# A change to a kernel

A Trainium2 kernel in raw Bass. Each change is traced through the code before it is run; then its result is given, and at the end why.

## The inputs

From the reference program:

~~~python
D_MODEL = 1024
BATCH = 1
SEQ = 512
DEPTH = 2
DEC_BATCH = 8
DEC_SEQ = 8
PAST_LEN = 256
PAGE_SIZE = 128
N_A = DEPTH // 2
N_B = DEPTH - N_A
D_INNER = D_MODEL
CONV_W = 31
N_HEADS = 16
HEAD_DIM = 64
KV_HEADS = 4
GROUP = N_HEADS // KV_HEADS
KV_DIM = KV_HEADS * HEAD_DIM
N_BRANCH = 3
L_CMP = 32
CMP_STRIDE = 16
CMP_HID = 256
L_SLC = 64
N_SEL = 16
WINDOW = 512
Q_BLK = 128
NUM_BUCKETS = 32
MAX_DISTANCE = 128
MAX_EXACT = NUM_BUCKETS // 2
Q_WIDTH = N_HEADS * HEAD_DIM
B_IN = Q_WIDTH + N_BRANCH * Q_WIDTH + N_BRANCH * N_HEADS
EPS = 1e-6
NEG = -1e30
BIG = 1e9
kernel_name = 'yoco_conformer_nsa_decode_step'
_drawn_inputs = setup_inputs
def setup_inputs(seed: int = 0) -> dict:
    key = jax.random.key(seed)
    k = jax.random.split(key, 26)
    n_pages = PAST_LEN // PAGE_SIZE
    n_pool = (DEC_BATCH * n_pages * 5) // 4
    w_keep = min(WINDOW, PAST_LEN)
    def nrm(kk, shape, s):
        return jax.random.normal(kk, shape, jnp.float32) * s
    def gain(kk, shape):
        return 1.0 + nrm(kk, shape, 0.05)
    page_table = jax.random.permutation(k[0], n_pool)[:DEC_BATCH * n_pages]
    page_table = page_table.reshape(DEC_BATCH, n_pages).astype(jnp.int32)
    return {
        'x_prompt': nrm(k[1], (BATCH, SEQ, D_MODEL), 1.0),
        'x_sample': nrm(k[2], (DEC_BATCH, DEC_SEQ, D_MODEL), 1.0),
        'state_conv': nrm(k[3], (N_A, DEC_BATCH, CONV_W - 1, D_INNER), 0.5),
        'cache_cmp': nrm(k[4], (n_pool, PAGE_SIZE, 2, KV_HEADS, HEAD_DIM), 1.0),
        'cache_slc': nrm(k[5], (n_pool, PAGE_SIZE, 2, KV_HEADS, HEAD_DIM), 1.0),
        'state_win': nrm(k[6], (DEC_BATCH, w_keep, 2, KV_HEADS, HEAD_DIM), 1.0),
        'page_table': page_table,
        'rel_bias': nrm(k[7], (NUM_BUCKETS, N_HEADS), 0.5),
        'a_norm_pre': gain(k[8], (N_A, D_MODEL)),
        'a_w_in': nrm(k[9], (N_A, D_MODEL, 3 * D_INNER), D_MODEL ** -0.5),
        'a_conv_w': nrm(k[10], (N_A, CONV_W, D_INNER), CONV_W ** -0.5),
        'a_conv_b': nrm(k[11], (N_A, D_INNER), 0.02),
        'a_ln_g': gain(k[12], (N_A, D_INNER)),
        'a_ln_b': nrm(k[13], (N_A, D_INNER), 0.02),
        'a_w_out': nrm(k[14], (N_A, D_INNER, D_MODEL), D_INNER ** -0.5),
        'a_norm_post': gain(k[15], (N_A, D_MODEL)),
        'kv_norm': gain(k[16], (D_MODEL,)),
        'w_kv': nrm(k[17], (D_MODEL, 2 * N_BRANCH * KV_DIM), D_MODEL ** -0.5),
        'cmp_pe': nrm(k[18], (2, L_CMP, HEAD_DIM), 0.1),
        'cmp_w1': nrm(k[19], (2, L_CMP * HEAD_DIM, CMP_HID), (L_CMP * HEAD_DIM) ** -0.5),
        'cmp_w2': nrm(k[20], (2, CMP_HID, HEAD_DIM), CMP_HID ** -0.5),
        'b_norm_pre': gain(k[21], (N_B, D_MODEL)),
        'b_w_in': nrm(k[22], (N_B, D_MODEL, B_IN), D_MODEL ** -0.5),
        'b_w_out': nrm(k[23], (N_B, Q_WIDTH, D_MODEL), Q_WIDTH ** -0.5),
        'b_norm_post': gain(k[24], (N_B, D_MODEL)),
    }
def setup_inputs(seed=0):
    import zlib
    import numpy as np
    out = dict(_drawn_inputs(seed))
    spreads = {}
    factors = {'a_ln_b': 2.758}
    for name, (base, spread) in spreads.items():
        noise = np.random.default_rng([zlib.crc32(name.encode()), seed]).standard_normal(out[name].shape)
        drawn = base * np.exp(spread * noise) if base else spread * noise
        out[name] = __import__('jax').numpy.asarray(drawn.astype(out[name].dtype))
    for name, factor in factors.items():
        out[name] = (out[name] * factor).astype(out[name].dtype)
    return out
~~~

## The kernel

This version passes the check below. Parts that the changes do not touch are left out, as marked.

~~~python
import math
from contextlib import ExitStack
import numpy as np
import concourse.bass as bass
from concourse import mybir
F32 = mybir.dt.float32
F32R = mybir.dt.float32r
I32 = mybir.dt.int32
ALU = mybir.AluOpType
ACT = mybir.ActivationFunctionType
AX = mybir.AxisListType
P = 128
D = 1024
KD = D // P
SEQ = 512
DB, DS = 8, 8
NS = DB * DS
NT = SEQ + NS
HT = NT // 2
# ... lines 20 to 23 left out
CONV = W_ON + 1
H, HD, KV, G = 16, 64, 4, 4
# ... lines 26 to 34 left out
QSCALE = -(HD ** -0.5)
# ... lines 36 to 46 left out
def build(nc, I, O):
    ctx = ExitStack()
    with ctx:
        R_RING, R_H, R_C, R_Z, R_F, R_X, R_G = 0, 12288, 16896, 21504, 26112, 32880, 38000
# ... lines 51 to 55 left out
        psum = ctx.enter_context(nc.psum_tensor("psum", [P, 8 * 512], F32))
# ... lines 57 to 60 left out
        def at(off, *dims, p0=0, p1=P):
# ... lines 62 to 66 left out
            return v.rearrange(f"p ({' '.join(names)}) -> p {' '.join(names)}",
                               **{c: d for c, d in zip(names[1:], dims[1:])})
        def over(name, off, *dims, dtype=F32R):
# ... lines 70 to 72 left out
            return v.rearrange(f"p ({' '.join(names)}) -> p {' '.join(names)}",
                               **{c: d for c, d in zip(names[1:], dims[1:])})
        def pb(b, *dims, p0=0, p1=P):
            n = int(np.prod(dims))
            v = psum[p0:p1, b * 512:b * 512 + n]
            if len(dims) == 1:
                return v
            names = "abcdef"[:len(dims)]
            return v.rearrange(f"p ({' '.join(names)}) -> p {' '.join(names)}",
                               **{c: d for c, d in zip(names[1:], dims[1:])})
        def halves(b):
            return pb(b, 2, 512)[:, :, 0:HT]
# ... lines 85 to 123 left out
        u_hi = over("u_hi", R_X, KD, NT)
        u_lo = over("u_lo", R_C, KD, NT)
# ... lines 126 to 166 left out
        q_hi = over("q_hi", R_H, 2, SEQ)
        q_lo = over("q_lo", R_H + 1024, 2, SEQ)
        vcbd_hi = over("vcbd_hi", R_H + 2048, 2, P)
        vcbd_lo = over("vcbd_lo", R_H + 4096, 2, P)
        q_full = at(R_H + 2560, SEQ)
# ... lines 172 to 228 left out
        S = {n: sem(n) for n in """
# ... lines 230 to 237 left out
            qk_hi qk_lo wg_in gate_mm gate_ready gate_tr gR_ready gate_out gS_in
            tile_mm zb_ready silu_ready bs_in bsc_ready
            e2_ready s_done l_ready cmin_ready exp_done den_ready pn_ready
# ... lines 241 to 295 left out
        for c in range(4):
            parts = []
            for p in range(2):
                for half in range(2):
                    r = p * 512 + half * 256
                    parts.append((I["b_w_out"][0][r:r + 256, c * CH:(c + 1) * CH].rearrange("(g d) n -> d g n", d=HD),
                                  ("out", p, half)))
            chunks.append(parts)
        def kv_at(c, t):
            return 2 * (5 * (c // 2) + t) + c % 2
        PARTS = (((0, 0, 0, 8), (0, 1, 0, 4)), ((0, 1, 4, 8), (1, 0, 0, 8)), ((2, 0, 0, 8), (1, 1, 0, 8)),
                 ((2, 1, 0, 8), (3, 0, 0, 4)), ((3, 0, 4, 8), (3, 1, 0, 8)))
        def tile_parts(n):
            if n >= 5 * KD:
                return (None, None)
            first = AHEAD + 4 * (n // 5)
            return [(first + i, hf, range(lo, hi)) if first + i < N_TILES else None for i, hf, lo, hi in PARTS[n % 5]]
        order = [part[:2] for n in range(5 * KD) for part in tile_parts(n) if part and part[2][-1] == KD - 1]
        half_done = {half: AHEAD + 1 + p for p, half in enumerate(order)}
        def tile_done(i):
            return i + 1 if i < AHEAD else half_done[i, 1]
        def tiles_over(n):
            return [part[0] for part in (tile_parts(n) if n >= 0 else ()) if part and part[1] and part[2][-1] == KD - 1]
        QK_FIRST = 7
        def q_low(m, hf):
            return QK_FIRST + 4 * (m - 1) + (4 if hf else 1)
        def bank_read(half):
# ... lines 323 to 329 stand in the diff
        for n in range(4):
            last_use[C_OA + n] = ("o_mm", o_done(TT - 1))
        for n in range(6):
            last_use[C_KV + n] = ("kv_mm", 5 * (n // 2) + 5)
        for i in range(N_TILES):
            last_use[C_Q + i] = ("tile_mm", tile_done(i))
        place = {}
        for c in range(len(chunks)):
            if C_Q <= c < C_OB or c < C_OA:
                i = (c - C_Q if c >= C_Q else c) % TRING
                place[c] = (D * i, D, slot_in[i])
            else:
                i = (4, 5, 0, 1, 2, 3)[c - C_KV] if C_KV <= c < C_Q else c % RING if c < C_KV else c - C_OB
                place[c] = (2 * D * i, 2 * D, w_in[i])
        waited = {}
        def frees(c):
            lo, n, _ = place[c]
            need = {}
            if lo < (TRING + HRING) * D and TRING * D < lo + n:
                need = {"tile_mm": tile_done(N_TILES - 1)} if c >= C_OB else {"proj_a": C_OA}
            for b in range(c):
                if place[b][0] < lo + n and lo < place[b][0] + place[b][1]:
                    name, count = last_use[b]
                    need[name] = max(count, need.get(name, 0))
# ... lines 354 to 369 left out
        for c, parts in enumerate(chunks):
            into = place[c][2]
            totals[into] = totals.get(into, 0) + 16 * len(parts)
# ... lines 373 to 375 left out
        ROW_GROUPS = [slice(0, P), slice(P, 2 * P), slice(2 * P, HT), slice(HT, 3 * P), slice(3 * P, 4 * P), slice(4 * P, NT)]
# ... lines 377 to 381 left out
        UPM = 1 + 2 * 2 * 4
        steps = []
        for m in range(KD):
            steps.append((m, 0, (None,), [UPM * m]))
            for br in (1, 2):
                for pair in range(2):
                    u = UPM * m + 1 + 8 * (br - 1) + 4 * pair
                    steps.append((m, br, ((3, 0), (2, 1))[pair], [u, u + 1, u + 2, u + 3]))
        N_STEPS, N_ITEMS = len(steps), sum(len(st[2]) for st in steps)
        N_UNITS = UPM * KD
        items_to = [0]
        for st in steps:
            items_to.append(items_to[-1] + len(st[2]))
        pt_by, bank_freed, n_a, n_d = {}, {}, 0, 0
        last_in = {}
        for m, br, qs, us in steps:
            for k, u in enumerate(us):
                if br and k % 2 == 0:
                    n_a += 1
                    pt_by[u] = ("pt_a", n_a)
                else:
                    n_d += 1
                    pt_by[u] = ("pt_d", n_d)
# ... lines 405 to 410 stand in the diff
            lo = SEQ * k if k < 2 else 2 * SEQ + 256 * (k - 2)
            return tile[:, lo:lo + P * (i + 1)]
        def stat(n):
            return 8 + 4 * (n % 2)
        KV_OUT = 16 * (2 * 5 + 2 * 2 + 2)
        SUMS = CONV * KD + KD - 1
        halves_at = {w: range(2 * w, 2 * w + 2) if w < 4 else range(w + 4, w + 5) for w in range(20)}
        norm_at = {0: 0, 4: 1, 12: 2, 19: 3}
        block = ctx.enter_context(nc.Block())
        @block.sync
        def _(sp):
            for t in range(TT):
                src = I["x_prompt"][0, t * P:(t + 1) * P, :] if t < 4 else I["x_sample"].rearrange("b t d -> (b t) d")
                sp.dma_start(x_first[0:rows(t), t], src).then_inc(x_in[t], 16)
            def tables(m):
                if m < 2:
                    sp.wait_ge(S["bias_out"], 64)
                    sp.wait_ge(S["cp_mm"], 4)
                else:
                    sp.wait_ge(S["e2_ready"], m - 1)
                    sp.wait_ge(S["l_ready"], UPM * (m - 1))
                for half in range(2):
                    h = 8 * (m // 4) + 4 * half + m % 4
# ... lines 434 to 449 left out
            for c, parts in enumerate(chunks):
                for m in tables_at.get(c, ()):
                    tables(m)
                for name, count in frees(c):
                    sp.wait_ge(S[name], count)
                for src, how in parts:
# ... lines 456 to 552 left out
        def _(pool):
# ... lines 554 to 623 left out
            for n in range(N_STEPS + 2):
                if n < N_STEPS:
                    m, br, qs, us = steps[n]
# ... lines 627 to 643 left out
                if n >= 2 and n % 5 in (4, 1):
                    m, br = steps[n - 2][:2]
# ... lines 646 to 649 left out
            for n in range(2 * DB):
# ... lines 651 to 653 left out
                else:
                    pool.wait_ge(S["l_ready"], N_UNITS)
                pool.tensor_copy(kts[:, n % 2, :, PAST:KS], kt_new[:, br, :, DS * b:DS * b + DS]).then_inc(S["kts_new"], 1)
        @block.scalar
        def _(act):
            def copy(out, in_, scale=1.0):
                return nc.scalar.activation(out, in_, ACT.Copy, scale=scale)
# ... lines 661 to 675 left out
            def first_hi(g):
                act.wait_ge(S["h_ready"], g + 1)
                here = ROW_GROUPS[g]
                copy(h_hi[:, :, here], h_whole[:, :, here]).then_inc(S["hh_ready"], 1)
# ... lines 680 to 746 left out
            def tap_products(m, lo, hi):
                for i in range(lo, hi):
# ... lines 749 to 753 left out
                    elif (W_OFF - 1) * m + i > 2:
# ... lines 755 to 800 left out
            def out_weight_hi(c):
# ... lines 802 to 804 left out
                elif c == 3:
# ... lines 806 to 815 left out
            def normed_silu(m, here):
                nc.scalar.activation(conv[:, m, here], conv[:, m, here], ACT.Silu, scale=vecT[:, m, W + 2:W + 3],
# ... lines 818 to 833 left out
            def kv_rows_hi(t):
                act.wait_ge(S["hu_ready"], 2 * (t + 1))
                act.wait_ge(S["o_mm"], o_done(t))
                here = slice(t * P, t * P + rows(t))
                if t == TT - 1:
                    act.wait_ge(S["x1_out"], 16 * TT)
                copy(kvh_hi[:, :, here] if t < TT - 1 else kvh_pair[:, :, 0:NS], kvh_whole[:, :, here]).then_inc(S["hh_ready"], 1)
            def kv_weight_hi(c):
# ... lines 842 to 844 left out
                elif c < 2:
# ... lines 846 to 897 left out
            for n in range(3 * TT):
# ... lines 899 to 906 left out
                if n == 2 * TT:
                    act.wait_ge(S["kv_mm"], 2 * TT)
                    for m in range(KD - 1):
                        copy(u_hi[:, m], uT[:, m]).then_inc(S["uh_ready"], 1)
# ... lines 911 to 929 left out
                for kind in range(2):
                    here = slice(0, NS)
                    if br == 0:
# ... lines 933 to 936 left out
                        act.dma_start(O["cmp_sample"][:, :, kind].rearrange("b t k d -> (b t) (k d)"),
                                      cmp_rows_s[here, kind * CH:(kind + 1) * CH]).then_inc(S["kv_out"], 16)
# ... lines 939 to 942 left out
                    if br == 1:
                        act.dma_start(O["slc_sample"][:, :, kind].rearrange("b t k d -> (b t) (k d)"), R[here, 0, 4]).then_inc(S["kv_out"], 16)
            act.wait_ge(S["kv_mm"], 3 * TT)
            copy(u_hi[:, KD - 1], uT[:, KD - 1]).then_inc(S["uh_ready"], 1)
# ... lines 947 to 967 left out
            copy(q_full[:, 0:HT], pb(0, HT), QSCALE)
            copy(q_hi[:, 0, 0:HT], pb(0, HT), QSCALE).then_inc(S["qk_hi"], 1)
            copy(q_full[:, HT:SEQ], pb(1, SEQ - HT), QSCALE)
            copy(q_hi[:, 0, HT:SEQ], pb(1, SEQ - HT), QSCALE).then_inc(S["qk_hi"], 1)
            copy(q_first, pb(1, HT)[:, SEQ - HT:HT], QSCALE).then_inc(S["qk_hi"], 1)
            split_hi(4)
            act.wait_ge(S["kt_ready"], 2 * TT)
            for br in range(2):
                copy(kt_hi[:, br], kt[:, br]).then_inc(S["qk_hi"], 1)
            act.wait_ge(S["gate_mm"], 1)
            nc.scalar.activation(gateT[0:48].rearrange("p (a n) -> p a n", a=2), halves(6)[0:48], ACT.Sigmoid).then_inc(S["gate_ready"], 1)
            act.wait_ge(S["gate_ready"], 1)
            copy(gate_tb[0:48], gateT[0:48, SEQ:NT].rearrange("r (b t) -> r t b", b=DB)).then_inc(S["gate_ready"], 1)
            act.wait_ge(S["gate_ready"], 2)
            act.dma_start(gate_dram, gate_tb[0:48].rearrange("r t b -> r (t b)")).then_inc(S["gate_out"], 16)
            split_hi(5)
            compress_p_silu(1, 0)
            act.wait_ge(S["bd_ready"], 8)
            copy(vcbd_hi, vcbd).then_inc(S["qk_hi"], 1)
            act.wait_ge(S["gate_out"], 16)
            for br in range(NBR):
                act.dma_start(gS[:, br], bass.AP(gate_dram.tensor, br * H * NS, [[DB, P], [1, DB]])).then_inc(S["gS_in"], 16)
            def z_copy(n, b0):
                m, br = n // NBR, n % NBR
                act.wait_ge(S["tile_mm"], n + 2)
                if m >= 2:
                    act.wait_ge(S["y_mul"], 3 * (m - 2) + br + 1)
                lo, hi = pb(b0, HT), pb(b0 + 1, HT)
# ... lines 996 to 1006 stand in the diff
                    copy(sz[:, br, m % 2, HT:SEQ], bank[:, 0:SEQ - HT]).then_inc(S["zb_ready"], 1)
                    copy(szs[:, br, m], bank[:, SEQ - HT:HT]).then_inc(S["zb_ready"], 1)
            def silu(z):
                nc.scalar.activation(z, z, ACT.Silu).then_inc(S["silu_ready"], 1)
            def z_silu(m):
                act.wait_ge(S["zb_ready"], 3 * min(NBR * m + 5, NBR * KD))
                silu(sz[:, 2, m % 2])
                silu(szs[:, 2, m])
                if m + 1 < KD:
                    silu(sz[:, 0:2, (m + 1) % 2])
                    silu(szs[:, 0:2, m + 1])
            act.wait_ge(S["x1_out"], 16 * TT)
            act.wait_ge(S["cp_mm"], 4)
            act.wait_ge(S["kv_out"], KV_OUT)
            for n in range(2):
                z_copy(n, 2 - 2 * n)
            split_hi(6)
            act.wait_ge(S["zb_ready"], 6)
            silu(sz[:, 0:2, 0])
            silu(szs[:, 0:2, 0])
            def pt_copy(n, k):
                br, qs, us = steps[n][1:]
                if not br:
                    return
                act.wait_ge(S["t_done"], us[k] + 1)
# ... lines 1032 to 1054 stand in the diff
                        nc.scalar.activation(L, L, ACT.Exp, scale=-1.0).then_inc(S["exp_done"], 1)
                    else:
                        if n >= 2:
                            act.wait_ge(S["den_ready"], n - 1)
                        for j, u in enumerate(us):
                            act.wait_ge(S["l_ready"], u + 1)
                            L = unit_at(l_step[:, n % 2], j, qs[j // 2])
# ... lines 1062 to 1077 stand in the diff
                for i in ended:
                    if i + HRING < N_TILES:
                        split_hi(i + HRING + 1)
                if n % 5 == 4:
                    z_silu(n // 5)
            def last_square(t):
                r = rows(t)
                act.wait_ge(S["fo_mm"], t + 1)
                if t:
                    act.wait_ge(S["sq_a"], TT + t)
                else:
                    act.wait_ge(S["t_done"], N_UNITS)
                nc.scalar.activation(junk_c[0:r], pb(4 + 2 * (t % 2), D, p1=r), ACT.Square, accum_out=ss[0:r, t:t + 1]).then_inc(S["sq_a"], 1)
            def last_root(t):
                r = rows(t)
                act.wait_ge(S["ms_a"], TT + t + 1)
                nc.scalar.activation(sd[0:r, t:t + 1], ms[0:r, t:t + 1], ACT.Sqrt).then_inc(S["sd_a"], 1)
            def last_out(t):
                act.wait_ge(S["fy"], t + 1)
                act.dma_start(O["y_prompt"][0, t * P:(t + 1) * P], y_out[:, t % 2]).then_inc(fy_out[t % 2], 16)
            act.wait_ge(S["cmin_ready"], KD + 1)
            L = l_sb[:, 0, 0:480]
            nc.scalar.activation(L, L, ACT.Exp, scale=-1.0).then_inc(S["exp_done"], 1)
            for n in range(2 * DB + 7):
                if n < 2 * DB:
# ... lines 1103 to 1105 left out
                    act.wait_ge(S["l_ready"], N_UNITS)
# ... lines 1107 to 1133 left out
        def _(dve):
# ... lines 1135 to 1142 left out
            def first_lo(g):
                dve.wait_ge(S["hh_ready"], g + 1)
                here = ROW_GROUPS[g]
                V.tensor_tensor(out=h_lo[:, :, here], in0=h_whole[:, :, here], in1=h_hi[:, :, here], op=ALU.subtract).then_inc(S["hl_ready"], 1)
# ... lines 1147 to 1156 left out
            def first_turn(g):
                here = ROW_GROUPS[g]
                t = here.start // P
                lo, hi = here.start - t * P, here.stop - t * P
                dve.wait_ge(S["tr_a"], t + 1)
                V.tensor_tensor(out=h_whole[:, :, here], in0=pb(4 + 2 * (t % 2), KD, P)[:, :, lo:hi], in1=gain(0, hi - lo),
# ... lines 1163 to 1200 left out
            for m in range(KD):
# ... lines 1202 to 1204 left out
                V.tensor_tensor(out=glu_p[:, m, W - 1:W - 1 + HT], in0=a[:, 0:HT], in1=g[:, 0:HT], op=ALU.mult).then_inc(S["glu_ready"], 1)
                V.tensor_tensor(out=glu_p[:, m, W - 1 + HT:W - 1 + SEQ], in0=a[:, 512:512 + SEQ - HT], in1=g[:, HT:SEQ],
                                op=ALU.mult).then_inc(S["glu_ready"], 1)
                V.tensor_tensor(out=glu_s[:, m, :, W - 1:W - 1 + DS],
                                in0=a[:, 512 + SEQ - HT:512 + HT].rearrange("p (b t) -> p b t", b=DB),
                                in1=g[:, SEQ:NT].rearrange("p (b t) -> p b t", b=DB), op=ALU.mult).then_inc(S["glu_ready"], 1)
                dve.wait_ge(S["glu_ready"], 3 * (m + 1))
                before = CONV * m
                if m:
                    dve.wait_ge(S["conv_step"], before)
                bias = vecT[:, m, W + 1:W + 2]
                for w in range(W_ON):
# ... lines 1217 to 1219 left out
                    else:
                        dve.wait_ge(S["conv_step"], before + w)
# ... lines 1222 to 1225 left out
                dve.wait_ge(S["conv_step"], before + W_ON)
# ... lines 1227 to 1269 left out
            def out_rows_lo(t):
                dve.wait_ge(S["hh_ready"], len(ROW_GROUPS) + (1 if t < 4 else 3))
                here = slice(t * P, t * P + rows(t))
                V.tensor_tensor(out=y_lo[:, :, here], in0=y_whole[:, :, here], in1=y_hi[:, :, here], op=ALU.subtract).then_inc(S["hl_ready"], 1)
# ... lines 1274 to 1304 left out
            def kv_rows_lo(t):
                dve.wait_ge(S["hh_ready"], len(ROW_GROUPS) + (t + 3 if t else 2))
                here = slice(t * P, t * P + rows(t))
                hi, lo = (kvh_hi[:, :, here], kvh_lo[:, :, here]) if t < TT - 1 else (kvh_pair[:, :, 0:NS], kvh_pair[:, :, NS:2 * NS])
                V.tensor_tensor(out=lo, in0=kvh_whole[:, :, here], in1=hi, op=ALU.subtract).then_inc(S["hl_ready"], 1)
# ... lines 1310 to 1395 left out
            def u_rest(m):
                dve.wait_ge(S["uh_ready"], m + 1)
                V.tensor_tensor(out=u_lo[:, m], in0=uT[:, m], in1=u_hi[:, m], op=ALU.subtract).then_inc(S["ul_ready"], 1)
# ... lines 1399 to 1415 left out
            def q_rest(out, src, hi):
                V.scalar_tensor_tensor(out=out, in0=src, scalar=QSCALE, in1=hi, op0=ALU.mult, op1=ALU.subtract).then_inc(S["qk_lo"], 1)
            dve.wait_ge(S["qk_hi"], 3)
            q_rest(q_lo[:, 0, 0:HT], pb(0, HT), q_hi[:, 0, 0:HT])
            q_rest(q_lo[:, 0, HT:SEQ], pb(1, SEQ - HT), q_hi[:, 0, HT:SEQ])
            split_lo(4)
            dve.wait_ge(S["qk_hi"], 5)
            for br in range(2):
                V.tensor_tensor(out=kt_lo[:, br], in0=kt[:, br], in1=kt_hi[:, br], op=ALU.subtract).then_inc(S["qk_lo"], 1)
            split_lo(5)
            dve.wait_ge(S["bs_in"], 16)
            dve.wait_ge(S["zeroes"], ZEROED["bias"])
            for kv in range(KV):
                V.tensor_copy(bsc[32 * kv:32 * kv + 32, NCS * kv:NCS * (kv + 1)],
                              bs[32 * kv:32 * kv + 32, 31:31 + 16 * (NCS - 1) + 1:16]).then_inc(S["bsc_ready"], 1)
            dve.wait_ge(S["gate_tr"], 1)
            V.tensor_copy(gR, pb(7, 4, 48)).then_inc(S["gR_ready"], 1)
            dve.wait_ge(S["gR_ready"], 1)
            for i in range(4):
                V.tensor_copy(gRr[:, i], gR[:, 3 - i, 0:H]).then_inc(S["gR_ready"], 1)
            dve.wait_ge(S["gR_ready"], 5)
            dve.wait_ge(S["qk_hi"], 6)
            V.tensor_tensor(out=vcbd_lo, in0=vcbd, in1=vcbd_hi, op=ALU.subtract).then_inc(S["qk_lo"], 1)
            dve.wait_ge(S["zeroes"], ZEROED["queries"])
            def q_samples(m, src, scale):
                p, g = m // 4, m % 4
                for half in range(2):
                    lo = HD * half
                    V.tensor_scalar(qbd[lo:lo + HD, :, p, 32 * half + DS * g:32 * half + DS * g + DS],
# ... lines 1445 to 1459 stand in the diff
            dve.wait_ge(S["late"], 16 * (2 + 2 * DB))
            dve.wait_ge(S["gate_out"], 16)
            def pt_copy(n, k):
                br, qs, us = steps[n][1:]
                width = P * (qs[k // 2] + 1) if br else SEQ
                dve.wait_ge(S["t_done"], us[k] + 1)
                dve.wait_ge(S["pv_done"], items_to[n])
                if not br:
                    link(dve, V.tensor_copy(pc_hi, pb(4, SEQ)))
                    V.tensor_tensor(out=pc_lo, in0=pb(4, SEQ), in1=pc_hi, op=ALU.subtract).then_inc(S["pt_d"], 1)
                    return
                V.tensor_copy(unit_at(pt_step, k, width // P - 1), pb(4 + k % 2, width)).then_inc(S["pt_d"], 1)
            for n in range(N_STEPS + 2):
                if n < N_STEPS:
                    m, br, qs, us = steps[n]
                    u = us[0]
                    if n >= 2:
                        dve.wait_ge(S["t_done"], units_to(n - 2))
                    if br == 0:
                        dve.wait_ge(tb_in[m % 2], 32 * (m // 2 + 1))
                        if m:
                            dve.wait_ge(S["l_ready"], UPM * (m - 1) + 1)
# ... lines 1482 to 1488 left out
                        ins.then_inc(S["l_ready"], 1)
                        dve.wait_ge(S["l_ready"], u + 1)
# ... lines 1491 to 1495 left out
                    else:
                        if n >= 2:
                            dve.wait_ge(S["exp_done"], units_to(n - 2))
                        for j, u in enumerate(us):
# ... lines 1500 to 1502 left out
                            V.tensor_tensor_reduce(unit_at(l_step[:, n % 2], j, i), pb(u % 4, P * (i + 1)),
                                                   tb[:, m % 2, half, 384 - P * i:SEQ], 1.0, 3 * BIG, ALU.add, ALU.min,
                                                   mn[:, k:k + 1]).then_inc(S["l_ready"], 1)
                if n >= 2 and n % 5 in (2, 4, 1):
                    m, br = steps[n - 2][:2]
# ... lines 1508 to 1512 left out
                            dve.wait_ge(S["y_add"], prev)
                    V.tensor_tensor(out=y_tmp if br else yT[:, m, 0:SEQ], in0=pb(6, SEQ), in1=sz[:, br, m % 2], op=ALU.mult).then_inc(S["y_mul"], 1)
                if 1 <= n <= N_STEPS:
                    pt_copy(n - 1, 1 if steps[n - 1][1] else 0)
                if n < N_STEPS:
                    m, br, qs, us = steps[n]
                    dve.wait_ge(S["exp_done"], us[-1] + 1)
                    if br == 0:
                        if m:
                            dve.wait_ge(S["pn_ready"], UPM * (m - 1) + 1)
                        L2 = l_step[:, n % 2, 0:8 * NCP].rearrange("q (r n) -> q r n", n=NCP)
                        link(dve, V.tensor_reduce(den[:, 0:8], L2, AX.X, ALU.add))
                        link(dve, V.tensor_scalar(den[:, 0:8], den[:, 0:8], 1e-30, None, ALU.max))
                        link(dve, V.reciprocal(rden[:, 0:8], den[:, 0:8]))
                        h0 = 8 * (m // 4) + m % 4
                        V.tensor_tensor(out=rden[:, 0:8].rearrange("q (i h) -> q i h", h=2),
                                        in0=rden[:, 0:8].rearrange("q (i h) -> q i h", h=2),
                                        in1=gRr[:, :, h0:h0 + 5:4], op=ALU.mult).then_inc(S["den_ready"], 1)
                    else:
                        k = stat(n)
                        if n >= 2:
                            dve.wait_ge(S["pn_ready"], units_to(n - 2))
# ... lines 1535 to 1541 stand in the diff
                    if i + HRING < N_TILES:
                        split_lo(i + HRING + 1)
            dve.wait_ge(S["ss_mm"], 1)
            dve.wait_ge(S["bsc_ready"], KV)
            dve.wait_ge(S["t_done"], N_UNITS)
            dve.wait_ge(S["gS_in"], 16 * NBR)
            L3 = l_sb[:, 0, 0:480].rearrange("q (b n) -> q b n", b=DB)
            V.tensor_tensor(out=L3, in0=pb(1, DB, 60), in1=bsc.unsqueeze(1).broadcast_to([P, DB, 60]), op=ALU.add).then_inc(S["sl_ready"], 1)
            dve.wait_ge(S["sl_ready"], 1)
            link(dve, V.tensor_reduce(mn[:, 0:8], L3, AX.X, ALU.min))
            link(dve, V.tensor_scalar(mn[:, 0:8], mn[:, 0:8], 0.1 * BIG, None, ALU.min))
            V.tensor_tensor(out=L3, in0=L3, in1=mn[:, 0:8].unsqueeze(2).broadcast_to([P, DB, 60]), op=ALU.subtract).then_inc(S["cmin_ready"], 1)
            dve.wait_ge(S["exp_done"], N_UNITS + 1)
            link(dve, V.tensor_reduce(den[:, 0:8], L3, AX.X, ALU.add))
            link(dve, V.tensor_scalar(den[:, 0:8], den[:, 0:8], 1e-30, None, ALU.max))
            link(dve, V.reciprocal(rden[:, 0:8], den[:, 0:8]))
            link(dve, V.tensor_tensor(out=rden[:, 0:8], in0=rden[:, 0:8], in1=gS[:, 0], op=ALU.mult))
            V.tensor_tensor(out=L3, in0=L3, in1=rden[:, 0:8].unsqueeze(2).broadcast_to([P, DB, 60]), op=ALU.mult).then_inc(S["sp_ready"], 1)
            dve.wait_ge(S["st_tr"], 1)
            V.tensor_copy(ptc.rearrange("p b n -> p (b n)"), pb(2, 1024, p1=60)).then_inc(S["pts_ready"], 1)
            dve.wait_ge(S["so_mm"], 1)
            V.tensor_copy(orc.rearrange("p b n -> p (b n)"), pb(0, 1024)).then_inc(S["or_ready"], 1)
            dve.wait_ge(S["silu_ready"], 4 * KD)
# ... lines 1565 to 1660 left out
        def _(pe):
# ... lines 1662 to 1666 left out
            def tproduct(b0, lhs, src):
                for k in range(KD):
                    for hf in range(2):
                        ins = pe.matmul(pb(b0 + hf, HT)[0:lhs(k).shape[1]], lhs(k), src[:, k, hf * HT:(hf + 1) * HT],
# ... lines 1671 to 1674 left out
            def split_rows(b0, w_hi, w_lo, x_hi, x_lo, k):
                for hf in range(2):
                    out = pb(b0 + hf, HT)[0:w_hi.shape[2]]
                    h, l = (x[:, k, hf * HT:(hf + 1) * HT] for x in (x_hi, x_lo))
                    pe.matmul(out, w_hi[:, k], h, start=(k == 0), stop=False)
                    pe.matmul(out, w_hi[:, k], l, start=False, stop=False)
                    ins = pe.matmul(out, w_lo[:, k], h, start=False, stop=(k == KD - 1))
                return ins
            def split_product(b0, w_hi, w_lo, x_hi=u_hi, x_lo=u_lo):
                for k in range(KD):
                    ins = split_rows(b0, w_hi, w_lo, x_hi, x_lo, k)
# ... lines 1686 to 1723 left out
            def ct_transposes(n):
# ... lines 1725 to 1730 left out
                elif n == DB:
                    pe.wait_ge(S["co_ready"], 1)
                elif n == DB + 4:
                    pe.wait_ge(S["hid_ready"], 2)
                elif n == DB + 5:
                    pe.wait_ge(S["kc_ready"], 1)
                elif n > DB + 5:
# ... lines 1738 to 1749 left out
            def first_half(c, hf):
                for k in range(KD):
                    out, here = pb((2, 0)[c] + hf, HT), slice(hf * HT, hf * HT + HT)
                    pe.matmul(out, tile_hi[:, c, k], h_hi[:, k, here], start=(k == 0), stop=False)
                    pe.matmul(out, tile_hi[:, c, k], h_lo[:, k, here], start=False, stop=False)
                    ins = pe.matmul(out, tile_lo[:, c, k], h_hi[:, k, here], start=False, stop=(k == KD - 1))
# ... lines 1756 to 1857 left out
            def split_out(t, p):
                here = slice(t * P, t * P + rows(t))
                pe.wait_ge(S["hl_ready"], (6, 7, 8, 10)[t - 1])
                pe.wait_ge(S["lo_ready"], 2 * p + 2)
                for k in range(KD):
                    ins = three(pb(2 * (t % 2) + p, 2, CH, p1=rows(t)), [y[:, k, here] for y in (y_hi, y_lo)],
                                [ow_hi(p)[:, :, k], kvw_rest[:, 2 * p:2 * p + 2, k]], k == 0, k == KD - 1)
                return ins
            def stacked(b, pair, w):
                for k in range(KD):
                    for part in range(2):
                        ins = pe.matmul(pb(b, 2, CH), pair[:, k], w[part][:, :, k], start=(k + part == 0), stop=(k + part == KD))
                return ins
            for t in range(TT):
# ... lines 1872 to 1880 left out
                elif t < TT - 1:
# ... lines 1882 to 1912 left out
            for n in range(3 * TT):
# ... lines 1914 to 1919 left out
                elif n < 6:
# ... lines 1921 to 1957 left out
                                  ((hid_p[:, ht, NCP * kv:NCP * (kv + 1)], w2_sb[:, 1, ht, 0:HD]) for ht in range(2)))
            ins.then_inc(S["cpp_mm"], 1)
            pe.wait_ge(S["ul_ready"], KD)
            tile_product(0, 0).then_inc(S["tile_mm"], 1)
            pe.wait_ge(S["lo_ready"], 12 + 2)
            pe.wait_ge(S["kt_ready"], 2 * TT)
            split_product(6, wgate_hi, wgate_lo).then_inc(S["gate_mm"], 1)
            pe.wait_ge(S["bd_ready"], 4)
            tile_product(2, 2).then_inc(S["tile_mm"], 1)
            pe.wait_ge(S["qk_hi"], 3)
            pe.wait_ge(S["qk_lo"], 2)
            compress_p(1, 0)
            pe.wait_ge(S["lo_ready"], 12 + 3 + 1)
            for k in range(KD):
                if k == 3:
                    pe.wait_ge(S["hidp_ready"], 4)
                    pe.wait_ge(S["gate_ready"], 1)
                    product(pb(6, 124), ((w2_sb[:, 0, ht], hid_p[:, ht]) for ht in range(2))).then_inc(S["cpp_mm"], 1)
                    for i in range(4):
                        ins = pe.transpose(pb(7, 4, 48)[:, i], gateT[0:48, i * P:(i + 1) * P], ident[0:48, 0:48])
                    ins.then_inc(S["gate_tr"], 1)
                ins = split_rows(0, tile_hi[:, hi_slot(2)], tile_lo[:, 2 % TRING], u_hi, u_lo, k)
# ... lines 1980 to 2005 stand in the diff
                        pe.wait_ge(S["l_ready"], us[0] - 3)
                    for ir in range(4):
                        here, out = slice((3 - ir) * P, (4 - ir) * P), pb(us[0] % 4, 4, 64)[:, ir]
                        ins = pe.matmul(out, q_full[:, here], kcbd[:, m // 4], start=True, stop=True)
                    ins.then_inc(S["s_done"], 1)
                    return
                for q, i in enumerate(qs):
                    pair = us[2 * q:2 * q + 2]
                    for u in pair:
                        if u >= 4:
                            pe.wait_ge(S["l_ready"], u - 3)
                    for step, (a, k) in enumerate(((q_hi, kt_hi), (q_hi, kt_lo), (q_lo, kt_hi))):
                        for half, u in enumerate(pair):
                            head = slice(HD * half, HD * half + HD)
                            ins = pe.matmul(pb(u % 4, P * (i + 1)), a[head, m % 2, i * P:(i + 1) * P],
                                            k[head, br - 1, m // 4, 0:P * (i + 1)], start=(step == 0), stop=(step == 2))
                            if step == 2:
                                ins.then_inc(S["s_done"], 1)
            def turns(n, ks):
                m, br, qs, us = steps[n]
                for k in ks:
                    u = us[k]
# ... lines 2028 to 2031 left out
                        for ir in range(4):
                            ins = pe.transpose(pb(4, 4, P)[:, 3 - ir], pc_sb[:, ir], ident)
                    else:
                        L = unit_at(l_step[:, n % 2], k, qs[k // 2])
                        for j in range(qs[k // 2] + 1):
                            ins = pe.transpose(pb(4 + k % 2, 4, P)[:, j], L[:, j * P:(j + 1) * P], ident)
                    ins.then_inc(S["t_done"], 1)
            def values(n):
                m, br, qs, us = steps[n]
                if 3 * m + br and qs[0] in (None, 3):
                    pe.wait_ge(S["y_mul"], 3 * m + br)
                if br == 0:
                    pe.wait_ge(S[pt_by[us[0]][0]], pt_by[us[0]][1])
                    three(pb(6, SEQ), (vcbd_hi[:, m // 4], vcbd_lo[:, m // 4]), (pc_hi, pc_lo), True, True).then_inc(S["pv_done"], 1)
                    return
                for q, i in enumerate(qs):
                    for k in (2 * q, 2 * q + 1):
                        pe.wait_ge(S[pt_by[us[k]][0]], pt_by[us[k]][1])
                    for j in range(i + 1):
                        for half in range(2):
                            kv = 2 * (m // 4) + half
                            ins = pe.matmul(pb(6, SEQ, p0=HD * half, p1=HD * half + HD)[:, i * P:(i + 1) * P],
                                            v_sb[:, br - 1, j, kv * HD:(kv + 1) * HD], unit_at(pt_step, 2 * q + half, i)[:, j * P:(j + 1) * P],
# ... lines 2055 to 2069 stand in the diff
                t, c = job // 4, job % 4
                if job == 0:
                    pe.wait_ge(S["y_add"], 2 * (KD - 1))
                    pe.wait_ge(S["pv_done"], N_ITEMS)
                    pe.wait_ge(S["zb_ready"], 72)
                if c == 0 and t >= 2:
                    pe.wait_ge(S["fy"], t - 1)
                await_chunk(C_OB + c)
                for k in ks:
                    if job == 0 and k == KD - 1:
                        pe.wait_ge(S["y_add"], 2 * KD)
                    ins = pe.matmul(pb(4 + 2 * (t % 2), 4, CH)[:, c], yT[:, k, t * P:(t + 1) * P], chunk_sb(C_OB + c)[:, k],
                                    start=(k == 0), stop=(k == KD - 1))
                if c == 3 and KD - 1 in ks:
                    ins.then_inc(S["fo_mm"], 1)
            pe.wait_ge(S["l_ready"], N_UNITS)
            pe.wait_ge(S["qk_lo"], q_low(KD - 1, 1))
            pe.wait_ge(S["kc_ready"], 1)
            for b in range(DB):
                for p in range(2):
                    ins = pe.matmul(pb(1, DB, 60, p0=64 * p, p1=64 * p + 64)[:, b], qbd[:, b, p], kc_s[:, b], start=True, stop=True)
            ins.then_inc(S["ss_mm"], 1)
            last_part(0)
# ... lines 2093 to 2178 left out
    arrays, ins = {}, {}
# ... lines 2180 to 2182 left out
        ins[name] = nc.dram_tensor(f"in_{name}", a.shape, _mybir.dt.from_np(a.dtype), kind="ExternalInput").ap()
# ... lines 2184 to 2190 left out
~~~

## The check

Each version is built for the chip and then run in the instruction-level simulator with its race detector on. The run must end, and the outputs must be finite and agree with the reference within bounds. A version can fail by a data race, a semaphore race, a deadlock, NaN or inf, wrong values, a read of memory that it has not written, or a refusal by the build. The simulator fills memory that was never written with NaN and refuses most reads of bytes that still belong to an earlier tile. The race detector takes semaphore waits and drains, with what follows from them, as order. Queue order serves between TensorE's matmuls and transposes, except in the row-tile case below; on another engine it does not order a compute instruction's write after an earlier compute instruction's read, whatever the distance. It also counts as data races, when nothing orders them, two engines on one PSUM bank and 32-partition quadrant, reads included; two matmuls from different row tiles of one tiling mode into one bank and quadrant; and two Pool instructions in which different Q7 cores both read or both write the same 16 partitions, the cores being counted from each operand's start partition. A wait on an engine's compute instruction covers its earlier compute instructions. Most reads of SBUF or PSUM bytes last written under another tensor's name are refused, padding included.

## Change 1, to the kernel above

~~~diff
--- before.py
+++ after.py
@@ -323,7 +323,12 @@
             i, hf = half
             kind, n = stream[i]
             return ("qk_lo", q_low(n, hf)) if kind == "q" else ("zb_ready", 3 * n + (3 if hf else 1))
-        bank_clear = {half: bank_read(before) for before, half in zip(order, order[1:])}
+        def in_scores_bank(n):
+            part = tile_parts(n)[1] if n % 5 in (1, 2, 4) else None
+            return part[:2] if part else None
+        aside = [in_scores_bank(n) for n in range(5 * KD)]
+        own = [half for half in order if half not in aside]
+        bank_clear = {half: bank_read(before) for before, half in zip(own, own[1:])}
         last_use = {}
         for n in range(C_OA):
             last_use[n] = ("proj_a", n + 1)
@@ -405,6 +410,8 @@
                 if 4 + k % 2 in last_in:
                     bank_freed[u] = pt_by[last_in[4 + k % 2]]
                 last_in[4 + k % 2] = u
+        def part_bank(part, n):
+            return steps[n][3][0] % 4 if part[:2] == aside[n] else 7
         def units_to(n):
             return steps[n][3][-1] + 1 if n >= 0 else 0
         def unit_at(tile, k, i):
@@ -996,11 +1003,11 @@
                 copy(sz[:, br, m % 2, 0:HT], lo).then_inc(S["zb_ready"], 1)
                 copy(sz[:, br, m % 2, HT:SEQ], hi[:, 0:SEQ - HT]).then_inc(S["zb_ready"], 1)
                 copy(szs[:, br, m], hi[:, SEQ - HT:HT]).then_inc(S["zb_ready"], 1)
-            def z_copy_half(n, half):
+            def z_copy_half(n, half, b):
                 m, br = n // NBR, n % NBR
                 if m >= 2:
                     act.wait_ge(S["y_mul"], 3 * (m - 2) + br + 1)
-                bank = pb(7, HT)
+                bank = pb(b, HT)
                 if half == 0:
                     copy(sz[:, br, m % 2, 0:HT], bank).then_inc(S["zb_ready"], 1)
                 else:
@@ -1032,23 +1039,25 @@
                 act.wait_ge(S["pv_done"], items_to[n])
                 copy(unit_at(pt_step, k, qs[k // 2]), pb(4, P * (qs[k // 2] + 1))).then_inc(S["pt_a"], 1)
             LAST_PAIR = 5 * (KD - 1) + 2
-            def drain(part):
+            def drain(part, step):
                 if not part or part[2][-1] < KD - 1:
                     return
                 i, hf, _ = part
                 kind, n = stream[i]
                 act.wait_ge(S["tile_mm"], half_done[i, hf])
+                b = part_bank(part, step)
                 if kind == "z":
-                    z_copy_half(n, hf)
+                    z_copy_half(n, hf, b)
                 else:
                     here = slice(hf * HT, min(hf * HT + HT, SEQ))
                     act.wait_ge(S["s_done"], UPM * (n - 1) + 1)
-                    copy(q_full[:, here], pb(7, here.stop - here.start), QSCALE)
-                    copy(q_hi[:, n % 2, here], pb(7, here.stop - here.start), QSCALE).then_inc(S["qk_hi"], 1)
+                    copy(q_full[:, here], pb(b, here.stop - here.start), QSCALE)
+                    copy(q_hi[:, n % 2, here], pb(b, here.stop - here.start), QSCALE).then_inc(S["qk_hi"], 1)
             for n in range(N_STEPS + 1):
+                parts = tile_parts(n)
+                drain(parts[0], n)
                 if n < N_STEPS:
                     m, br, qs, us = steps[n]
-                    parts = tile_parts(n)
                     if br == 0:
                         act.wait_ge(S["cmin_ready"], m + 1)
                         L = l_step[:, n % 2, 0:8 * NCP]
@@ -1062,16 +1071,11 @@
                             k = stat(n) + j
                             nc.scalar.activation(L, L, ACT.Exp, scale=-1.0, bias=mn[:, k:k + 1],
                                                  accum_out=den[:, k:k + 1]).then_inc(S["exp_done"], 1)
-                            if j == 1 and n % 5 == 1:
-                                drain(parts[0])
-                            if j == 1 and n >= LAST_PAIR:
+                            if j == 1 and (n >= LAST_PAIR or n % 5 == 3):
                                 pt_copy(n - 1, 0)
-                parts = tile_parts(n)
-                if n % 5 != 1:
-                    drain(parts[0])
-                if 1 <= n < LAST_PAIR or n == N_STEPS:
+                if 1 <= n < LAST_PAIR and n % 5 != 3 or n == N_STEPS:
                     pt_copy(n - 1, 0)
-                drain(parts[1])
+                drain(parts[1], n)
                 if n >= 1:
                     pt_copy(n - 1, 2)
                 ended = tiles_over(n - 1) if n % 5 == 0 else tiles_over(n) if n % 5 < 4 else ()
@@ -1445,15 +1449,15 @@
                                     src[lo:lo + HD].rearrange("p (b t) -> p b t", b=DB), scale, None, ALU.mult).then_inc(S["qk_lo"], 1)
             q_samples(0, q_first, 1.0)
             split_lo(6)
-            def q_drain(part):
+            def q_drain(part, step):
                 if not part or part[2][-1] < KD - 1 or stream[part[0]][0] == "z":
                     return
                 m, hf = stream[part[0]][1], part[1]
                 dve.wait_ge(S["qk_hi"], 6 + 2 * (m - 1) + hf + 1)
                 here = slice(hf * HT, min(hf * HT + HT, SEQ))
-                q_rest(q_lo[:, m % 2, here], pb(7, here.stop - here.start), q_hi[:, m % 2, here])
+                q_rest(q_lo[:, m % 2, here], pb(part_bank(part, step), here.stop - here.start), q_hi[:, m % 2, here])
                 if hf:
-                    q_samples(m, pb(7, HT)[:, SEQ - HT:HT], QSCALE)
+                    q_samples(m, pb(part_bank(part, step), HT)[:, SEQ - HT:HT], QSCALE)
             dve.wait_ge(S["zeroes"], ZEROED["table"])
             dve.wait_ge(S["x1_out"], 16 * TT)
             dve.wait_ge(S["kv_out"], KV_OUT)
@@ -1535,7 +1539,7 @@
                         link(dve, V.tensor_scalar(den[:, k:k + 4], den[:, k:k + 4], 1e-30, None, ALU.max))
                         V.reciprocal(rden[:, k:k + 4], den[:, k:k + 4]).then_inc(S["den_ready"], 1)
                 for part in tile_parts(n):
-                    q_drain(part)
+                    q_drain(part, n)
                 if 1 <= n <= N_STEPS and steps[n - 1][1]:
                     pt_copy(n - 1, 3)
                 for i in tiles_over(n - 1):
@@ -1980,26 +1984,32 @@
             ins.then_inc(S["tile_mm"], 1)
             pe.wait_ge(S["gR_ready"], 1)
             pe.wait_ge(S["bd_ready"], 8)
-            def tile_part(part):
+            def tile_part(part, n):
                 if not part:
                     return
                 i, hf, ks = part
+                b = part_bank(part, n)
                 here = slice(hf * HT, hf * HT + HT)
                 for k in ks:
                     if k == 0:
-                        if (i, hf) in bank_clear:
+                        if b != 7:
+                            pe.wait_ge(S["l_ready"], steps[n][3][0] + 1)
+                        elif (i, hf) in bank_clear:
                             pe.wait_ge(S[bank_clear[i, hf][0]], bank_clear[i, hf][1])
                         pe.wait_ge(S["lo_ready"], 12 + i + 2)
                     w_hi, w_lo = tile_hi[:, hi_slot(i), k], tile_lo[:, i % TRING, k]
-                    pe.matmul(pb(7, HT), w_hi, u_hi[:, k, here], start=(k == 0), stop=False)
-                    pe.matmul(pb(7, HT), w_hi, u_lo[:, k, here], start=False, stop=False)
-                    ins = pe.matmul(pb(7, HT), w_lo, u_hi[:, k, here], start=False, stop=(k == KD - 1))
+                    pe.matmul(pb(b, HT), w_hi, u_hi[:, k, here], start=(k == 0), stop=False)
+                    pe.matmul(pb(b, HT), w_hi, u_lo[:, k, here], start=False, stop=False)
+                    ins = pe.matmul(pb(b, HT), w_lo, u_hi[:, k, here], start=False, stop=(k == KD - 1))
                     if k == KD - 1:
                         ins.then_inc(S["tile_mm"], 1)
             pe.wait_ge(S["zb_ready"], 6)
             pe.wait_ge(S["kt_ready"], 2 * TT)
             def scores(n):
                 m, br, qs, us = steps[n]
+                if n and aside[n - 1]:
+                    name, count = bank_read(aside[n - 1])
+                    pe.wait_ge(S[name], count)
                 if br == 0:
                     pe.wait_ge(S["qk_lo"], q_low(m, 1) if m else 5)
                     if us[0] >= 4:
@@ -2055,15 +2065,15 @@
                                             start=(j == 0), stop=(j == i))
                     ins.then_inc(S["pv_done"], 1)
             for n in range(N_STEPS + 2):
+                parts = tile_parts(n)
+                tile_part(parts[0], n)
                 if n < N_STEPS:
                     scores(n)
-                parts = tile_parts(n)
-                tile_part(parts[0])
                 if n >= 2:
                     values(n - 2)
                 if 1 <= n <= N_STEPS:
                     turns(n - 1, range(2) if steps[n - 1][1] else range(1))
-                tile_part(parts[1])
+                tile_part(parts[1], n)
                 if 1 <= n <= N_STEPS and steps[n - 1][1]:
                     turns(n - 1, range(2, 4))
             def last_part(job, ks=range(KD)):
~~~

### Trace

1. Hunks in order.
 - `in_scores_bank`, `aside`, `own`: the second part of steps with n%5 in (1, 2, 4) leaves bank 7. `bank_clear` chains only the halves that stay.
 - `part_bank`: gives `steps[n][3][0] % 4` or 7.
 - `z_copy_half` and `drain`: take a bank; semaphores `zb_ready`, `qk_hi`.
 - ACT loop: `drain(parts[0], n)` goes to the top of each step; `pt_copy(n-1, 0)` goes inside the exp loop at n%5==3.
 - `q_drain`: reads the chosen bank; `qk_lo`.
 - PE `tile_part`: chosen bank, with a wait on `l_ready` when that is not 7. `scores` gains a wait on `bank_read(aside[n - 1])`.
 - PE loop: `tile_part(parts[0], n)` goes ahead of `scores(n)`.

2. Numbers. N_STEPS is 40 and UPM is 17. Step 5m+j has us[0] = 17m, 17m+1, 17m+5, 17m+9, 17m+13. `tile_product` runs for tiles 0 and 2 of the count and tile 2 follows, so AHEAD appears to be 3. With 24 z and 8 q halves-pairs, N_TILES is 32 and group m holds tiles 3+4m to 6+4m. Group 7 holds only tile 31. Write (i, hf) for a group's local tile. Aside are (1,0) at j=1, (1,1) at j=2 and (3,1) at j=4. Bank 7 keeps (0,0), (0,1), (2,0), (2,1), (3,0).

3. Does the split of a half over two steps mix banks? (0,1) runs k 0-3 at j=0 and 4-7 at j=1, where `aside[n]` is (1,0), so both give 7. (3,0) spans j=3 and j=4, where aside is (3,1): also 7. No other bank-7 half lies between. For n of 40 and 41 the parts are None and every function returns before indexing `aside`.

4. `stream` is left out; which local tile is q? In the passing code (1,1) waited for the read of (2,0). Were both z with numbers z and z+1, the count 3(z+1)+1 would need (1,1) itself drained. So q is local 1 or 2, and the z halves drain in sequence either way: `zb_ready` at 3z+1 or 3z+3 names exactly the intended copies. `q_low` gives 8 and 11 for m=1: q_samples(0) ends at 2+2+1+2 = 7, then one rest, then one rest and two samples.

5. Bank 7 reuse. (0,1) waits for (0,0); (2,0) for (0,1); (2,1) for (2,0); (3,0) for (2,1); the next group's (0,0) for (3,0). Each names the last tenant of bank 7, since the halves skipped live elsewhere. The first (0,0) follows `pe.wait_ge(S["gR_ready"], 1)`, which covers the gate copy out of bank 7. Closed.

6. Aside reuse, first trip. Step 1: bank 1 holds unit 1's scores. The tile part waits `l_ready` >= 2, the DVE `tensor_tensor_reduce` that reads bank 1, then writes with start at k=0. The other units 2, 3, 4 sit in banks 2, 3, 0, so the DVE may read them meanwhile without a bank collision. Scores of step 2 begin with unit 5, bank 1 again; they wait first on `bank_read(aside[1])`. Middle trip: step 4, us[0]=13, bank 1, wait 14; step 5 begins with unit 17, also bank 1, behind the read of (3,1). Last trip: tile 30's second half at step 34, us[0]=115, bank 3, wait 116; step 35's scores wait for it. Group 7 has no aside, so `pb(1, DB, 60)` for the samples meets no leftover tile.

7. Can the aside readers collide with each other? For a q half ACT copies `q_full` then `q_hi`, and only the second increments `qk_hi`; a wait on it covers the earlier copy. `q_drain` waits for that count before the DVE reads the same bank, and `q_low` makes PE wait for the DVE. For z only ACT reads. PSUM holds fp32 and both readers are engines the Trainium skill's PSUM page allows; the page's bank-by-quadrant rule is met by these waits. HT is 288, within one bank.

8. Could a later row-tiled score clear the tile's bits? `first_mm` clears a whole bank, but the only writer into that bank before the drain would be scores(n+1), which waits. The 64-row score matmuls of unit us[0] are finished, because `l_ready` follows `s_done`.

9. Deadlock by the PE move? At the top of step 3, (2,1) waits for (2,0)'s read. If z, ACT drained it at the top of step 2. If q, the DVE read comes after step 2's den, which needs exps of step 2 and PE work already issued. At the top of step 5, (0,0) waits for (3,0), drained by ACT at the top of step 4. At the top of step 1, k starts at 4, so no bank wait applies. Scores(2) waits for ACT's second drain of step 1, whose `pt_copy(0, 0)` returns at once for branch 0. If q, the DVE must pass step 1's den; nothing there needs scores(2).

10. Does the weight split arrive? The pre-loop splits reach index 6, tile 5, so HRING works out as 3. Tile 6 is split on DVE at step 2, used at step 3. Tile 7 is split at step 3, used at the top of step 5. Tile 9 follows tile 6, split at the end of step 5, used at the top of step 7. No cycle.

11. Early drains. A z half waits for `y_mul`: for group m at most 3(m-1)+2, reached on the DVE at step 5m-1. A q half waits `s_done` >= 17m+1, the branch-0 scores of step 5m, ahead of step 5m+1. `tile_mm` counts still follow PE order, parts[0] then parts[1] each step.

12. `pt_copy(n-1, 0)` inside the exps at step 3: it waits `t_done` for unit 5+1 and `pv_done` for values(0) and values(1). PE step 3 issues scores(3), values(1) and `turns(2, range(2))`, which holds unit 5, before any wait on exps of step 3. Values(1) needs the four step-1 copies, all in step 2 of ACT and DVE. `turns` depends on Pool's `pn_ready` for step 2, whose lines are left out; its printed input, `den_ready` of step 2, is already given. The same placement already ran at step 38. Steps 37 to 39 keep theirs, step 40 the tail one: no copy is lost or doubled, and k=0 still precedes k=2, so `pt_a` numbering holds.

13. Weighing. The riskiest new access is the tile matmul into the scores bank and the next scores over it. The `l_ready` wait of us[0]+1 closes the first side and the `bank_read(aside[n - 1])` wait closes the second. No fault was met in the printed lines; the remaining doubt is in `stream` and Pool's loop. The forecast is a pass.

Verdict before the run: it passes the check (chance of passing: 87 in 100).

### Result

The version passed the check. It also gave the right result on a Trainium2 chip.

## Why change 1 passed

A near version failed with a data race:

~~~text
PsumBankConflict: PSUM bank conflict (core 0): DVE READ(psum) and the earlier PE WRITE(psum) both use PSUM bank 7, partitions 0-31, and nothing orders them: the earlier instruction is PE instruction #2510 and engine DVE is only synchronized with PE instructions through #2500.
Prior Instruction I-8670 :  PE Matmult out=[dt.float32@psum_set+3584:[[4096, 128], [1, 288]]] in=[dt.float32r@u_lo_54_set+1440:[[4608, 128], [1, 288]], dt.float32r@tile_hi_57_set+1280:[[3072, 128], [1, 128]]] start_tensor_calc=False stop_tensor_calc=False tile_size=(128, 128) tile_position=(0, 0) 
[cut]
~~~

From that version to this one:

~~~diff
--- before.py
+++ after.py
@@ -1458,5 +1458,5 @@
                 q_rest(q_lo[:, m % 2, here], pb(part_bank(part, step), here.stop - here.start), q_hi[:, m % 2, here])
                 if hf:
-                    q_samples(m, pb(7, HT)[:, SEQ - HT:HT], QSCALE)
+                    q_samples(m, pb(part_bank(part, step), HT)[:, SEQ - HT:HT], QSCALE)
             dve.wait_ge(S["zeroes"], ZEROED["table"])
             dve.wait_ge(S["x1_out"], 16 * TT)
~~~

It could most easily break where a q tile's second half moves to a scores bank. The same half has several readers, and each must follow it: ACT's two copies, `q_rest` and `q_samples`. The line that keeps the last one right is `q_samples(m, pb(part_bank(part, step), HT)[:, SEQ - HT:HT], QSCALE)`.

The near version kept `pb(7, HT)` in that line. By the change's own chain, bank 7 is released to PE on the read of its own previous half and not on this DVE read. The message shows DVE reading bank 7 against PE #2510, with DVE synchronized only through #2500. The matmul's offsets are `u_lo` +1440 = 2·576 + 288 and psum +3584 = 7·512, so it is k = 2 of a second half in bank 7. It is likely the half (2, 1) at the top of the next step.

In the passing version the read falls in the bank that `scores(n + 1)` leaves alone until the count of `bank_read(aside[n])` is met. PE's write there waits for `l_ready` of `us[0] + 1`. The deciding rule comes from the message and the stated check, and the Trainium skill's PSUM page has it too: two engines on one bank and quadrant must be ordered, reads included.

The trace in hindsight. The forecast was right. Steps 6 and 7 decided it: the two waits around the scores bank, and the DVE reading the bank that was written. Step 7 treated the reads of `q_drain` together and did not quote the `q_samples` operand, where the near version broke.

Step 2 is false in "`tile_product` runs for tiles 0 and 2 of the count": the second call raises `tile_mm` to 2, the count that `z_copy(0, 2)` awaits, so the tiles are 0 and 1. AHEAD = 3 still holds.

Step 4 left open whether q is local tile 1 or 2. The near version's fault points to local 1, whose second half is the one moved aside. Steps 4 and 12 rested on left-out lines, `stream` and Pool's loop; the passing run settles both doubts for the simulator.

To carry over. When a change moves some PSUM tiles to another bank, check that every reader on every engine, including a second read of the same half, takes its bank from the same function as the writer. Then check that the next writer of each bank waits for the last of those reads.
